# A change to a kernel

A Trainium2 kernel in raw Bass. Each change is traced through the code before it is run; then its result is given, and at the end why.

## The inputs

From the reference program:

~~~python
D_MODEL = 1024
BATCH = 1
SEQ = 512
DEPTH = 2
N_A_LAYERS = DEPTH // 2
N_B_LAYERS = DEPTH - N_A_LAYERS
CONV_WIDTH = 3
N_HEADS = 16
HEAD_DIM = D_MODEL // N_HEADS
N_KV_HEADS = 4
GQA_GROUP = N_HEADS // N_KV_HEADS
CMP_BLOCK = 32
CMP_STRIDE = 16
CMP_HIDDEN = 4 * HEAD_DIM
SEL_BLOCK = 64
SEL_TOP = 16
WINDOW = 512
Q_BLOCK = 128
N_EXPERTS = 16
N_GROUPS = 4
EXPERTS_PER_GROUP = N_EXPERTS // N_GROUPS
TOP_K = 2
D_FF_EXPERT = D_MODEL // 2
ALPHA = (2 * DEPTH) ** 0.25
BETA = (8 * DEPTH) ** -0.25
LN_EPS = 1e-5
NEG = -1e30
FORCE = 1e9
kernel_name = "hybrid_shortconv_nsa_yoco_moe"
_drawn_inputs = setup_inputs
def setup_inputs(seed: int = 0) -> dict:
    key = jax.random.key(seed)
    ks = jax.random.split(key, 24)
    f32 = jnp.float32
    D = D_MODEL
    nrm = lambda k, shape, s: jax.random.normal(k, shape, f32) * s
    gate_pattern = jnp.repeat(jnp.array([0.0, 0.0, 1.0, 0.0, 0.0, 1.0], f32), D)
    return {
        "x": nrm(ks[0], (BATCH, SEQ, D), 1.0),
        "c": nrm(ks[1], (BATCH, D), 1.0),
        "ada_w": nrm(ks[2], (DEPTH, D, 6 * D), 0.1 * D ** -0.5),
        "ada_b": gate_pattern[None, :] + nrm(ks[3], (DEPTH, 6 * D), 0.02),
        "ln_g": 1.0 + nrm(ks[4], (DEPTH, 2, D), 0.02),
        "ln_b": nrm(ks[5], (DEPTH, 2, D), 0.02),
        "conv_w_in": nrm(ks[6], (N_A_LAYERS, D, 3 * D), D ** -0.5),
        "conv_w": nrm(ks[7], (N_A_LAYERS, CONV_WIDTH, D), CONV_WIDTH ** -0.5),
        "conv_b": nrm(ks[8], (N_A_LAYERS, D), 0.02),
        "conv_w_out": nrm(ks[9], (N_A_LAYERS, D, D), BETA * D ** -0.5),
        "w_kv": nrm(ks[10], (D, 6 * N_KV_HEADS * HEAD_DIM), D ** -0.5),
        "cmp_pe": nrm(ks[11], (2, CMP_BLOCK, HEAD_DIM), 0.02),
        "cmp_w1": nrm(ks[12], (2, CMP_BLOCK * HEAD_DIM, CMP_HIDDEN), (CMP_BLOCK * HEAD_DIM) ** -0.5),
        "cmp_b1": nrm(ks[13], (2, CMP_HIDDEN), 0.02),
        "cmp_w2": nrm(ks[14], (2, CMP_HIDDEN, HEAD_DIM), CMP_HIDDEN ** -0.5),
        "cmp_b2": nrm(ks[15], (2, HEAD_DIM), 0.02),
        "w_qg": nrm(ks[16], (N_B_LAYERS, D, N_HEADS * HEAD_DIM + 3 * N_HEADS), D ** -0.5),
        "b_g": nrm(ks[17], (N_B_LAYERS, 3 * N_HEADS), 0.02),
        "w_o": nrm(ks[18], (N_B_LAYERS, N_HEADS * HEAD_DIM, D), BETA * (N_HEADS * HEAD_DIM) ** -0.5),
        "router_w": nrm(ks[19], (D, N_EXPERTS), D ** -0.5),
        "router_bias": nrm(ks[20], (N_EXPERTS,), 0.01),
        "w_gu": nrm(ks[21], (DEPTH, N_EXPERTS, D, 2 * D_FF_EXPERT), D ** -0.5),
        "w_down": nrm(ks[22], (DEPTH, N_EXPERTS, D_FF_EXPERT, D), BETA * D_FF_EXPERT ** -0.5),
    }
def setup_inputs(seed=0):
    import zlib
    import numpy as np
    out = dict(_drawn_inputs(seed))
    spreads = {}
    factors = {'cmp_pe': 13.681, 'cmp_b1': 5.288, 'cmp_b2': 4.704, 'b_g': 26.675}
    for name, (base, spread) in spreads.items():
        noise = np.random.default_rng([zlib.crc32(name.encode()), seed]).standard_normal(out[name].shape)
        drawn = base * np.exp(spread * noise) if base else spread * noise
        out[name] = __import__('jax').numpy.asarray(drawn.astype(out[name].dtype))
    for name, factor in factors.items():
        out[name] = (out[name] * factor).astype(out[name].dtype)
    return out
~~~

## The kernel

This version passes the check below. Parts that the changes do not touch are left out, as marked.

~~~python
from contextlib import ExitStack
import concourse.bass as bass
from concourse import mybir
F32 = mybir.dt.float32
F32R = mybir.dt.float32r
BF16 = mybir.dt.bfloat16
U32 = mybir.dt.uint32
ALU = mybir.AluOpType
ACT = mybir.ActivationFunctionType
AX_X = mybir.AxisListType.X
P = 128
BANK = 512
D = 1024
SEQ = 512
DEPTH = 2
KD = D // P
TT = SEQ // P
# ... lines 18 to 20 left out
NE, NG, EPG, FF = 16, 4, 4, 512
# ... lines 22 to 33 left out
def hybrid_trunk(nc, x, c, ada_w, ada_b, ln_g, ln_b, conv_w_in, conv_w, conv_b, conv_w_out,
# ... lines 35 to 57 left out
    with ExitStack() as ctx:
# ... lines 59 to 63 left out
        def at(name, shape, dt, offset):
            return nc.alloc_sbuf_tensor_at(name, shape, dt, offset=offset)
# ... lines 66 to 72 left out
        class Count:
            pool = {}
            def __init__(self, name, total=0):
                if name not in Count.pool:
                    Count.pool[name] = [sem(name), 0]
                self.sem, self.base = Count.pool[name]
                Count.pool[name][1] += total
            def at(self, value):
                return self.sem, self.base + value
# ... lines 82 to 85 left out
        KB = 1024
        X0 = region(16416)
        U0 = region(32 * KB)
        V0 = region(32 * KB)
        S0 = region(40 * KB + 128)
        A0 = region(12 * KB)
        rows = at("rows", [P, 3, D], F32, A0)
        ident = new("ident", [P, P], F32)
        identb = new("identb", [P, P], BF16)
        ones_col = new("ones_col", [P, 1], F32)
# ... lines 96 to 109 left out
        bcol = new("bcol", [P, KD], F32)
        rbias = new("rbias", [P, NE], F32)
        xt = at("xt", [P, TT, D], F32, X0)
        z = at("z", [P, 4, SEQ + 2], F32, X0)
# ... lines 114 to 119 stand in the diff
        acc = at("acc", [P, 2, D], F32, S0 + 16 * KB)
        bias0 = at("bias0", [P, D], F32, S0 + 24 * KB)
        modrow = at("modrow", [P, D], F32, S0 + 28 * KB)
        ada2 = at("ada2", [P, NADA, D], F32, w_lo_at)
        acc2 = at("acc2", [P, 4, D], F32, X0)
        us = at("us", [P, 2, D], F32, S0 + 32 * KB)
        arow = at("arow", [P, D], F32, S0)
        brow = at("brow", [P, D], F32, S0 + 4 * KB)
        mod_r = at("mod_r", [4 * KD, P], F32, S0 + 21 * KB)
        ytmp = at("ytmp", [P, 2, BANK], F32, S0 + 17 * KB)
        small_rows = at("small_rows", [P, P], F32, U0)
        bank = [ctx.enter_context(nc.psum_tensor(f"bank{i}", [P, BANK], F32)) for i in range(8)]
# ... lines 132 to 141 left out
        dve_step = sem("dve_step")
# ... lines 143 to 156 left out
        def row(key):
            return rows[:, row_slot(key), :]
# ... lines 159 to 163 left out
        def load_block(sp, b, src):
            if b >= NRAW:
                sp.wait_ge(blk_used, b - NRAW + 1)
            sp.dma_start(shape_block(raw[:, b % NRAW, :], src), src).then_inc(raw_in[b % NRAW], 16)
        def split_hi(act, b):
# ... lines 169 to 171 left out
            nc.scalar.activation(w_hi[:, b % NSPLIT, :], raw[:, b % NRAW, :], ACT.Copy).then_inc(hi_done, 1)
        def split_lo(dve, b):
            dve.wait_ge(hi_done, b + 1)
            s = b % NRAW
            nc.vector.tensor_tensor(w_lo[:, s, :], raw[:, s, :], w_hi[:, b % NSPLIT, :].bitcast(F32),
                                    ALU.subtract).then_inc(lo_done, 1)
        def mm3(o, lh, ll, rh, rl, start, stop):
            nc.tensor.matmul(o, lh, rl, start=start, stop=False)
            nc.tensor.matmul(o, ll, rh, start=False, stop=False)
            return nc.tensor.matmul(o, lh, rh, start=False, stop=stop)
        def link(eng, count, step, ins):
            ins.then_inc(step, 1)
            count[0] += 1
            eng.wait_ge(step, count[0])
        dve_n = [0]
        def small_loads(eng):
            eng.wait_ge(small_clear, 1)
            half_swap = cmp_pe.rearrange("i (a h) d -> (i a) h d", h=2)
            for dst, src in (
# ... lines 191 to 198 left out
                eng.dma_start(dst, src).then_inc(small_in, 16)
        N_SMALL = 8
        def constants(pool):
            nc.gpsimd.memset(ident[:], 0.0).then_inc(const_step, 1)
# ... lines 203 to 209 left out
            nc.gpsimd.tensor_copy(identb[:], ident[:]).then_inc(const_step, 1)
# ... lines 211 to 220 left out
        class AdaPass:
            def __init__(self, j0, j1, ring, accs, bias, row_, n_ring, n_acc):
                self.j0, self.j1, self.ring, self.accs, self.bias, self.row = j0, j1, ring, accs, bias, row_
                self.n_ring, self.n_acc = n_ring, n_acc
                n = j1 - j0
                self.loaded = [Count(f"ada{j0}_in{i}", 16 * n * KD // n_ring) for i in range(n_ring)]
                self.cleared = Count("ada_cleared", n if bias is None else 1)
                self.bias_in, self.mac = Count(f"ada{j0}_bias_in", 16 * n), Count("ada_mac", n * KD)
                self.summed, self.row_made, self.stored = (Count("mod_sum", n), Count("mod_row", 2 * n),
                                                           Count("mod_stored", 16 * n))
# ... lines 231 to 255 left out
        def row_load(pool, key):
            kind, l, v = key
            if kind == "mod":
                j = mod_order.index((l, v))
                mod_stored(pool, j)
                src = scratch["mods"][j, :]
            else:
                src = (ln_g if kind == "g" else ln_b)[l, v]
            if row_count(key):
                pool.wait_ge(row_used[row_slot(key)], row_count(key))
            pool.dma_start(row(key), src.partition_broadcast(P)).then_inc(row_in[row_slot(key)], 16)
# ... lines 267 to 270 left out
        def ada_macs(dve, s, t0, n):
            for t in range(t0, min(t0 + n, (s.j1 - s.j0) * KD)):
# ... lines 273 to 283 left out
                nc.vector.scalar_tensor_tensor(out=a, in0=s.ring[:, t % s.n_ring, :], scalar=silu_c[:, k:k + 1],
                                               in1=a if k or s.bias is None else s.bias[:], op0=ALU.mult,
                                               op1=ALU.add).then_inc(s.mac.sem, 1)
        def mod_sums(pe, s, j, banks):
# ... lines 288 to 291 left out
            for h in range(2):
                m = nc.tensor.matmul(banks[h][0:1, :], ones_col[:, 0:1],
                                     s.accs[:, n % s.n_acc, h * BANK:(h + 1) * BANK], start=True, stop=True)
            m.then_inc(s.summed.sem, 1)
        def mod_rows(act, s, j, banks):
            n = j - s.j0
            act.wait_ge(*s.summed.at(n + 1))
            if n >= 1:
                act.wait_ge(*s.stored.at(16 * n))
            dst = s.row[0:1, n % s.n_acc, :] if s.bias is None else s.row[0:1, :]
            for h in range(2):
# ... lines 303 to 313 stand in the diff
                n = 2 * i + h
                if n >= 4:
                    pe.wait_ge(*s.lo.at(n - 3))
                for q in range(4):
                    t = nc.tensor.transpose(bank[s.banks[n % 4]][:, q * P:(q + 1) * P],
                                            src[:, (4 * h + q) * P:(4 * h + q + 1) * P], ident[:])
                t.then_inc(s.turned.sem, 1)
        def turn_act(act, s, dst_hi, i):
            for h in range(2):
                n = 2 * i + h
                act.wait_ge(*s.turned.at(n + 1))
# ... lines 325 to 330 stand in the diff
                dve.wait_ge(*s.hi.at(n + 1))
                part = (slice(None), slice(4 * h, 4 * h + 4), slice(i * P, (i + 1) * P))
                nc.vector.tensor_tensor(dst_lo[part], bank[s.banks[n % 4]][:].rearrange("p (k t) -> p k t", k=4),
                                        dst_hi[part].bitcast(F32), ALU.subtract).then_inc(s.lo.sem, 1)
        def modulate(dve, s, l, sc, sh, i):
# ... lines 336 to 338 left out
            if i >= 2:
                dve.wait_ge(*s.turned.at(2 * (i - 1)))
# ... lines 341 to 344 left out
            m = nc.vector.tensor_tensor(u, u, row(("mod", l, sh)), ALU.add).then_inc(s.ready.sem, 1)
            if i == TT - 1:
                dve.wait_ge(*s.ready.at(TT))
                row_free(dve, ("mod", l, sc), ("mod", l, sh))
        class Norm:
            def __init__(self, l, w):
                self.l, self.w, self.gate = l, w, ("mod", l, (G1, G2)[w])
                (self.stat, self.root, self.coef, self.norm, self.gain, self.done) = (
                    Count("ln_" + n, TT) for n in ("stat", "root", "coef", "norm", "gain", "done"))
        def norm_stats(dve, s, i):
            for h in range(2):
                b = nc.vector.bn_stats(ln_stat[:, i, 6 * h:6 * h + 6], xt[:, i, h * BANK:(h + 1) * BANK])
                b.then_inc(dve_step, 1)
                dve_n[0] += 1
            dve.wait_ge(dve_step, dve_n[0])
# ... lines 360 to 370 left out
        def norm_apply(act, s, i):
            act.wait_ge(*s.coef.at(i + 1))
            nc.scalar.activation(xt[:, i, :], xt[:, i, :], ACT.Identity, bias=ln_mv[:, i, 4:5],
                                 scale=ln_mv[:, i, 3:4]).then_inc(s.norm.sem, 1)
        def norm_gain(dve, s, i):
            if i == 0:
                wait_row(dve, ("g", s.l, s.w))
            dve.wait_ge(*s.norm.at(i + 1))
            nc.vector.tensor_tensor(xt[:, i, :], xt[:, i, :], row(("g", s.l, s.w)), ALU.mult).then_inc(s.gain.sem, 1)
            if i == TT - 1:
                dve.wait_ge(*s.gain.at(TT))
# ... lines 382 to 389 left out
        def norm_shift(pool, s, i):
            if i == 0:
                wait_row(pool, ("b", s.l, s.w))
            pool.wait_ge(*s.gain.at(i + 1))
            nc.gpsimd.tensor_tensor(xt[:, i, :], xt[:, i, :], row(("b", s.l, s.w)), ALU.add).then_inc(s.done.sem, 1)
            if i == TT - 1:
                pool.wait_ge(*s.done.at(TT))
# ... lines 397 to 404 stand in the diff
                self.b0, self.mm, self.res = b0, Count("proj_mm", 2 * (TT - 1)), Count("proj_gated", 2 * TT)
        def proj_pe(pe, s, b0, free):
            for n in range(2):
                for kh in range(2):
# ... lines 409 to 416 left out
                    for i in range(TT):
                        if n == 1 and kh == 0 and i == TT - 1:
                            pe.wait_ge(*moes[0].pre.at(1))
# ... lines 420 to 427 left out
        def proj_residual(dve, s, ln, n, i):
# ... lines 429 to 439 left out
            nc.vector.scalar_tensor_tensor(out=xt[:, i, h], in0=xt[:, i, h], scalar=ALPHA, in1=y,
                                           op0=ALU.mult, op1=ALU.add).then_inc(s.res.sem, 1)
        conv_c, conv_z, conv_t, conv_v, conv_hi, conv_lo = (sem("conv_" + n) for n in ("c", "z", "t", "v", "hi", "lo"))
# ... lines 443 to 477 left out
        def conv_act(act):
            for b in range(N_CIN):
                g, kh = b // 2, b % 2
                half, part = g // 3, g % 3
                if kh == 1:
                    if part == 0:
                        for m in range(4):
# ... lines 485 to 487 left out
                            else:
                                act.wait_ge(*turn_u.turned.at(2 * TT))
                            nc.scalar.activation(ct[:, m, :], bank[m][:], ACT.Copy).then_inc(conv_c, 1)
# ... lines 491 to 497 left out
                    if part == 2:
                        for m in range(4):
                            q = 4 * half + m
                            act.wait_ge(conv_v, q + 1)
                            nc.scalar.activation(v_hi[:, q, :], ct[:, m, :], ACT.Copy).then_inc(conv_hi, 1)
# ... lines 503 to 508 left out
        def conv_dve(dve):
            for b in range(N_CIN):
# ... lines 511 to 526 left out
                if kh == 1 and part == 1:
                    for tap in (1, 0):
                        for m in range(4):
# ... lines 530 to 532 left out
                            t = nc.vector.scalar_tensor_tensor(
                                out=ct[:, m, :], in0=z[:, m, tap:tap + SEQ],
                                scalar=small[:, C_CW + 8 * tap + q:C_CW + 8 * tap + q + 1], in1=ct[:, m, :],
                                op0=ALU.mult, op1=ALU.add)
                            t.then_inc(dve_step, 1)
                            dve_n[0] += 1
                        dve.wait_ge(dve_step, dve_n[0])
                if kh == 1 and part == 2:
                    for m in range(4):
                        q = 4 * half + m
                        dve.wait_ge(conv_hi, q + 1)
                        nc.vector.tensor_tensor(v_lo[:, q, :], ct[:, m, :], v_hi[:, q, :].bitcast(F32),
                                                ALU.subtract).then_inc(conv_lo, 1)
# ... lines 546 to 560 stand in the diff
            split_lo(dve, b0 + NSPLIT)
            dve.wait_ge(*s.logit.at(1))
            nc.vector.tensor_copy(mod_cols[:].rearrange("p i k -> p (i k)"), bank[s.proj_banks[7]][:, 0:4 * KD]
                                  ).then_inc(s.pre.sem, 1)
            dve.wait_ge(*s.pre.at(1))
            dve.wait_ge(*s.pre_in.at(16 * 7))
            sc, sh, g, b = (mod_cols[:, i, :] for i in range(4))
            link(dve, dve_n, dve_step, nc.vector.scalar_tensor_tensor(out=acol[:], in0=sc, scalar=1.0, in1=g,
                                                                      op0=ALU.add, op1=ALU.mult))
            link(dve, dve_n, dve_step, nc.vector.scalar_tensor_tensor(out=bcol[:], in0=sc, scalar=1.0, in1=b,
# ... lines 571 to 576 stand in the diff
            nc.vector.scalar_tensor_tensor(out=arow[:], in0=row(("mod", l, SC2)), scalar=1.0, in1=row(("g", l, 0)),
                                           op0=ALU.add, op1=ALU.mult).then_inc(s.pre.sem, 1)
            link(dve, dve_n, dve_step, nc.vector.scalar_tensor_tensor(
                out=us[:, 0, :], in0=row(("mod", l, SC2)), scalar=1.0, in1=row(("b", l, 0)), op0=ALU.add, op1=ALU.mult))
            dve.wait_ge(*s.pre.at(4))
            row_free(dve, ("mod", l, SC2))
            nc.vector.tensor_tensor(brow[:], us[:, 0, :], brow[:], ALU.add).then_inc(s.pre.sem, 1)
            dve.wait_ge(x_back, 16 * TT * times)
# ... lines 585 to 592 stand in the diff
                if i >= 1:
                    norm_coef(dve, ln, i - 1)
                dve.wait_ge(*proj.res.at(TT + i + 1))
# ... lines 596 to 606 stand in the diff
            for v in (SC2, SH2):
                mod_stored(pool, mod_order.index((l, v)))
            row_load(pool, ("mod", l, SC2))
            row_load(pool, ("g", l, 0))
# ... lines 611 to 613 left out
            for i, src in enumerate((scratch["mods"][mod_order.index((l, SC2)), :],
                                     scratch["mods"][mod_order.index((l, SH2)), :], ln_g[l, 0], ln_b[l, 0])):
                pool.dma_start(mod_r[KD * i:KD * (i + 1), :], src.rearrange("(k p) -> k p", p=P)).then_inc(s.pre_in.sem, 16)
            pool.dma_start(rw[:], router_w.rearrange("(k p) n -> p k n", p=P)).then_inc(s.pre_in.sem, 16)
            pool.dma_start(rbias[:], router_bias.partition_broadcast(P)).then_inc(s.pre_in.sem, 16)
            row_load(pool, ("mod", l, G1))
            for i in range(TT):
                u = us[:, i % 2, :]
                pool.wait_ge(*s.ln0.norm.at(i + 1))
                pool.wait_ge(*s.pre.at(5))
                if i >= 2:
                    pool.wait_ge(*s.u_out[i % 2].at(16))
# ... lines 626 to 639 stand in the diff
        sg = at("sg", [P, FF], F32, V0 + 8 * KB)
        hh = at("hh", [P, FF], F32, V0 + 10 * KB)
        ye = at("ye", [P, 2, D], F32, V0 + 12 * KB)
        xe_hi = at("xe_hi", [P, 2, KD, P], F32R, S0)
        xe_lo = at("xe_lo", [P, 2, KD, P], F32R, S0 + 8 * KB)
        ht_hi = at("ht_hi", [P, 4, P], F32R, S0 + 16 * KB)
        ht_lo = at("ht_lo", [P, 4, P], F32R, S0 + 18 * KB)
        yg = at("yg", [P, 2 * TT, D], F32, U0)
        rat = [R0]
        def rnew(name, shape, dt=F32):
            n = 1
            for s in shape[1:]:
                n *= s
            here = rat[0]
            rat[0] += (n * (2 if dt == BF16 else 4) + 31) // 32 * 32
            assert rat[0] <= S0 + 30 * KB
# ... lines 656 to 663 stand in the diff
        oh1 = rnew("oh1", [P, TT, NE])
        oh2 = rnew("oh2", [P, TT, NE])
        pos = rnew("pos", [P, TT, NE])
        pairs = rnew("pairs", [P, TT * NG, 6])
# ... lines 668 to 678 left out
        longest_u = rnew("longest_u", [P, 1], U32)
        class Moe:
            def __init__(self, l):
                self.l, self.b0, self.ln, self.ln0 = l, B_MOE[l], norms[l, 1], norms[l, 0]
# ... lines 683 to 692 stand in the diff
                    "oh_made", "tok_mm", "tok_made", "xg_turned", "xe_hi_made", "xe_lo_made", "sg_made", "h_made",
                    "h_turned", "ht_hi_made", "ht_lo_made", "y_made")}
                (self.oh_made, self.tok_mm, self.tok_made, self.xg_turned, self.xe_hi_made, self.xe_lo_made,
                 self.sg_made, self.h_made, self.h_turned, self.ht_hi_made, self.ht_lo_made, self.y_made) = each.values()
                self.y_w1, self.res = Count("moe_y_w1", TT), Count("moe_res", TT)
                self.turn = (turn_moe0, turn_moe1)[l]
                self.u_out = [Count(f"moe_u_out{i}", 32) for i in range(2)]
                self.xg_in = [Count(f"moe_xg_in{i}", 8 * NE) for i in range(2)]
                self.y_out = [Count(f"moe_y_out{i}", 8 * NE) for i in range(2)]
                self.yg_in = [Count(f"moe_yg_in{i}", 32) for i in range(TT)]
        moes = [Moe(l) for l in range(DEPTH)]
        def bc(ap, shape, axis):
# ... lines 705 to 720 stand in the diff
            pe.wait_ge(*s.pre_in.at(16 * 7))
            nc.tensor.transpose(bank[s.proj_banks[7]][:, 0:4 * KD], mod_r[:], ident[0:4 * KD, 0:4 * KD]
# ... lines 723 to 733 stand in the diff
            V = nc.vector
            full, grp = [P, TT, NE], [P, TT, NG]
            dve.wait_ge(*s.logit.at(2))
            lg = bank[s.proj_banks[4]][:, 0:TT * NE].rearrange("p (i e) -> p i e", e=NE)
            go(V.tensor_reduce(col[:, 0, :], lg, AX_X, ALU.max))
            V.tensor_tensor(aff[:], lg, bc(col[:, 0, :], full, 2), ALU.subtract).then_inc(s.exp_in.sem, 1)
            dve.wait_ge(*s.expd.at(1))
            go(V.tensor_reduce(col[:, 1, :], aff[:], AX_X, ALU.add))
            go(V.reciprocal(col[:, 1, :], col[:, 1, :]))
            go(V.tensor_tensor(aff[:], aff[:], bc(col[:, 1, :], full, 2), ALU.mult))
            go(V.tensor_tensor(bia[:], aff[:], bc(rbias[:], full, 1), ALU.add))
# ... lines 745 to 763 left out
            V.tensor_tensor(chosen[:], oh1[:], oh2[:], ALU.add).then_inc(s.chose.sem, 1)
# ... lines 765 to 771 left out
            dve.wait_ge(*s.posd.at(1))
            go(V.tensor_copy(pos[:], bank[5][:, 0:TT * NE].rearrange("p (i e) -> p i e", e=NE)))
            go(V.tensor_scalar(tmp[:], chosen[:], -4096.0, 4096.0, ALU.mult, ALU.add))
            V.tensor_tensor(posm[:, 0:NE, :].rearrange("p e i -> p i e"), tmp[:], pos[:], ALU.add).then_inc(s.listed.sem, 1)
        def places_dve(dve, s):
            def go(ins):
                link(dve, dve_n, dve_step, ins)
# ... lines 779 to 787 left out
            V.tensor_reduce(longest[:], bank[5][:, TT * NE:(TT + 1) * NE], AX_X, ALU.max).then_inc(s.listed.sem, 1)
# ... lines 789 to 791 left out
            def go(ins):
                link(dve, dve_n, dve_step, ins)
# ... lines 794 to 800 left out
        def places_pe(pe, s):
            pe.wait_ge(*s.chose.at(1))
# ... lines 803 to 807 left out
            m.then_inc(s.posd.sem, 1)
        def after(eng, semaphore, value):
            if not isinstance(value, int) or value > 0:
                if isinstance(semaphore, Count):
                    semaphore, value = semaphore.at(value)
                eng.wait_ge(semaphore, value)
        def one_hot(dve, s, pair, p):
            after(dve, s.tok_mm, 2 * pair + p - 1)
            shape = [P, TT, P]
            nc.vector.tensor_tensor(oneh[:, p, :, :], bc(slots[:], shape, 1),
                                    bc(posm[:, 2 * pair + p, :], shape, 2), ALU.is_equal).then_inc(s.oh_made.sem, 1)
# ... lines 819 to 825 left out
        def list_dve(dve, s, pair, p):
            dve.wait_ge(*s.tok_mm.at(2 * pair + p + 1))
            after(dve, s.xg_in[p], 16 * pair)
            nc.vector.tensor_scalar(tok[:, p, :], bank[7][:, 0:1], bank[7][:, 1:2], None, ALU.add).then_inc(s.tok_made.sem, 1)
# ... lines 830 to 852 left out
        def rows_dve(dve, s, pair, p):
            dve.wait_ge(*s.xe_hi_made.at(2 * pair + p + 1))
            for h in range(2):
                m = nc.vector.tensor_tensor(xe_lo[:, p, 4 * h:4 * h + 4, :],
                                            bank[6 + h][:].rearrange("p (k t) -> p k t", k=4),
                                            xe_hi[:, p, 4 * h:4 * h + 4, :].bitcast(F32), ALU.subtract)
            m.then_inc(s.xe_lo_made.sem, 1)
# ... lines 860 to 878 left out
        def step_hi(act, s, pair, p, i):
            b, slot, used, hslot = step_block(s, pair, p, i)
            if not isinstance(b, int) or b < B_END:
                act.wait_ge(raw_in[slot], 16 * used + 16)
                act.wait_ge(blk_used, b - NSPLIT + 1)
                nc.scalar.activation(w_hi[:, hslot, :], raw[:, slot, :], ACT.Copy).then_inc(hi_done, 1)
        def step_lo(dve, s, pair, p, i):
            b, slot, _, hslot = step_block(s, pair, p, i)
            if not isinstance(b, int) or b < B_END:
                dve.wait_ge(hi_done, b + 1)
                nc.vector.tensor_tensor(w_lo[:, slot, :], raw[:, slot, :], w_hi[:, hslot, :].bitcast(F32),
                                        ALU.subtract).then_inc(lo_done, 1)
# ... lines 891 to 955 left out
        def expert_dve(dve, s, pair, p, last=False):
# ... lines 957 to 968 left out
            nc.vector.tensor_tensor(ht_lo[:], bank[6][:].rearrange("p (k t) -> p k t", k=4),
                                    ht_hi[:].bitcast(F32), ALU.subtract).then_inc(s.ht_lo_made.sem, 1)
# ... lines 971 to 992 left out
        over_w = at("over_w", [P, KD, D], F32, V0)
        over_wd = at("over_wd", [P, 4, D], F32, S0)
        over_ht = at("over_ht", [P, 4, P], F32, S0 + 16 * KB)
# ... lines 996 to 1002 stand in the diff
            def __init__(self, l):
                (self.weights_in, self.gate_up, self.silu, self.h, self.turned, self.ht, self.down,
                 self.added, self.step) = (
                    sem(f"over{l}_" + n) for n in ("weights_in", "gate_up", "silu", "h", "turned", "ht",
                                                   "down", "added", "step"))
        overs = [Over(l) for l in range(DEPTH)]
        def if_over(eng, s):
            eng.wait_ge(*s.listed.at(3))
            return eng.If(eng.value_load(longest_u[0:1, 0:1], min_val=0, max_val=SEQ) > LIMIT)
# ... lines 1012 to 1024 left out
        def over_pe(pe, s):
            o = overs[s.l]
            with if_over(pe, s):
                pe.wait_ge(*s.y_made.at(NE))
                with pe.Fori(0, NE) as e:
                    pe.wait_ge(o.weights_in, 32 * e + 32)
                    for i in range(TT):
# ... lines 1032 to 1042 left out
                        m.then_inc(o.turned, 1)
# ... lines 1044 to 1050 left out
        def over_act(act, s):
            o = overs[s.l]
            with if_over(act, s):
                with act.Fori(0, NE) as e:
                    for i in range(TT):
                        act.wait_ge(o.gate_up, TT * e + i + 1)
                        nc.scalar.activation(over_sg[:], bank[0][:], ACT.Silu).then_inc(o.silu, 1)
                        act.wait_ge(o.turned, TT * e + i + 1)
                        nc.scalar.activation(over_ht[:], bank[6][:].rearrange("p (k t) -> p k t", k=4), ACT.Copy
                                             ).then_inc(o.ht, 1)
        def over_dve(dve, s):
            o, n = overs[s.l], [0]
            def go(ins):
                link(dve, n, o.step, ins)
# ... lines 1065 to 1071 stand in the diff
                over_k_view = over_k[:].rearrange("p e i -> p i e")
                go(V.tensor_tensor(over_k_view, oh1[:], bc(prow[:, 0, :], [P, TT, NE], 2), ALU.mult))
                go(V.tensor_tensor(over_tmp[:], oh2[:], bc(prow[:, 1, :], [P, TT, NE], 2), ALU.mult))
                go(V.tensor_tensor(over_k_view, over_k_view, over_tmp[:], ALU.add))
# ... lines 1076 to 1089 left out
                dve.wait_ge(*s.ln0.done.at(TT))
# ... lines 1091 to 1095 left out
        def moe_sp(sp, s, next_blocks):
# ... lines 1097 to 1102 left out
            for i in range(TT):
                sp.wait_ge(*s.u_made.at(2 * i + 2))
# ... lines 1105 to 1112 left out
            for b, src in next_blocks:
                load_block(sp, b, src)
            over_sp(sp, s)
        def moe_pool(pool, s):
            for p in range(2):
# ... lines 1118 to 1126 stand in the diff
                    row_load(pool, ("g", s.l, 1))
                    row_load(pool, ("b", s.l, 1))
            for p in range(2):
                pool.wait_ge(*s.y_out[p].at(16 * PAIRS))
# ... lines 1131 to 1141 left out
        def moe_act(act, s):
            act.wait_ge(*s.exp_in.at(1))
            nc.scalar.activation(aff[:], aff[:], ACT.Exp).then_inc(s.expd.sem, 1)
# ... lines 1145 to 1148 left out
            for i in range(TT):
                act.wait_ge(*s.yg_in[i].at(32))
                nc.scalar.activation(yg[:, 2 * i, :], yg[:, 2 * i, :], ACT.Copy, scale=wpass[:, 0, i:i + 1]
# ... lines 1152 to 1157 left out
        def moe_dve(dve, s):
            route_dve(dve, s)
            dve.wait_ge(*s.listed.at(1))
            one_hot(dve, s, 0, 0)
# ... lines 1162 to 1169 stand in the diff
            for i in range(TT + 1):
                if i >= 1:
                    norm_coef(dve, s.ln, i - 1)
                if i < TT:
                    if i == 0:
                        wait_row(dve, s.ln.gate)
                        dve.wait_ge(*s.ln0.done.at(TT))
                    dve.wait_ge(*s.y_w1.at(i + 1))
                    y = yg[:, 2 * i, :]
                    link(dve, dve_n, dve_step, nc.vector.scalar_tensor_tensor(
                        out=y, in0=yg[:, 2 * i + 1, :], scalar=wpass[:, 1, i:i + 1], in1=y, op0=ALU.mult, op1=ALU.add))
                    link(dve, dve_n, dve_step, nc.vector.tensor_tensor(y, y, row(s.ln.gate), ALU.mult))
                    nc.vector.scalar_tensor_tensor(out=xt[:, i, :], in0=xt[:, i, :], scalar=ALPHA, in1=y,
                                                   op0=ALU.mult, op1=ALU.add).then_inc(s.res.sem, 1)
# ... lines 1184 to 1187 left out
                if i >= 1:
                    norm_gain(dve, s.ln, i - 1)
        def moe_pe(pe, s, proj):
            front_pe(pe, s, proj)
# ... lines 1192 to 1198 stand in the diff
            all_experts(pe, expert_pe, s)
            over_pe(pe, s)
        SEL, WIN = 0, 1
        HC = 2
        NC4 = NKV * NCMP
        VW = HD
        vsw = at("vsw", [P, 2, TT, NKV, VW], F32, S0)
        S1 = S0 + (2 * TT * NKV * VW * 4 + 31) // 32 * 32
        kct = at("kct", [P, 4, SEQ], F32, S1)
# ... lines 1208 to 1258 left out
        def kv_pe(pe):
            for i in range(TT):
                turn_pe(pe, turn_x, xt[:, i, :], i)
            pe.wait_ge(*turn_x.lo.at(2 * TT))
# ... lines 1263 to 1297 left out
        def kv_act(act):
            for i in range(TT):
                turn_act(act, turn_x, u_hi, i)
            for g in range(3):
                split_hi(act, B_KV + 2 * g + NSPLIT)
                if g == 0:
                    for m in range(4):
# ... lines 1305 to 1308 left out
                        nc.scalar.activation(kct[:, m, :], bank[m][:], ACT.Copy).then_inc(kv_copy, 1)
                elif g == 1:
                    flat_act(act, 0)
                if g:
                    for m in range(2):
                        act.wait_ge(kv_mm, 3 + 5 * (g - 1) + m + 1)
                        src = bank[((4, 5), (2, 3))[g - 1][m]]
# ... lines 1316 to 1322 left out
        def kv_dve(dve):
            for i in range(TT):
                turn_dve(dve, turn_x, u_hi, u_lo, i)
            for g in range(3):
                split_lo(dve, B_KV + 2 * g + NSPLIT)
                if g:
                    for m in range(2):
                        src = bank[((4, 5), (2, 3))[g - 1][m]]
# ... lines 1331 to 1339 left out
                    for i in range(TT):
# ... lines 1341 to 1344 left out
                        src = bank[((6, 7, 0, 1), (4, 5, 6, 7))[g - 1][i]]
                        nc.vector.tensor_copy(vsw[:, g - 1, i, :, :],
                                              src[:, 0:2 * P].rearrange("p (h d) -> p h d", d=HD)).then_inc(kv_v, 1)
# ... lines 1348 to 1369 left out
        def flat_act(act, i):
# ... lines 1371 to 1373 left out
            nc.scalar.activation(fl_hi[:], fl[:], ACT.Copy).then_inc(fl_hi_made, 1)
        def flat_lo_dve(dve, i):
            dve.wait_ge(fl_hi_made, i + 1)
            nc.vector.tensor_tensor(fl_lo[:], fl[:], fl_hi[:].bitcast(F32), ALU.subtract).then_inc(fl_lo_made, 1)
# ... lines 1378 to 1426 left out
        def cmp_dve(dve):
# ... lines 1428 to 1438 left out
            for o in range(2):
                nc.vector.tensor_tensor(kc2_lo[o * HD:(o + 1) * HD, :, 0:NCMP],
                                        kcf[0:HD, :].rearrange("p (h n) -> p h n", n=NCMP),
                                        kc2_hi[0:HD, :, 0:NCMP].bitcast(F32), ALU.subtract).then_inc(kc_made, 1)
            dve.wait_ge(kc_mm, 2)
            nc.vector.tensor_tensor(vc[0:NCMP, :, :], bank[5][0:NCMP, 0:NKV * HD].rearrange("p (h d) -> p h d", d=HD),
                                    bc(vb2[0:NCMP, :], [NCMP, NKV, HD], 1), ALU.add).then_inc(kc_made, 1)
        SCALE = HD ** -0.5
        def q_pe(pe):
# ... lines 1448 to 1450 left out
            pe.wait_ge(*turn_q.lo.at(2 * TT))
# ... lines 1452 to 1489 left out
        def q_heads_dve(dve, g, c_):
            for h in range(2):
                dve.wait_ge(q_hi, 4 * g + 2 * c_ + h + 1)
                part, other = slice(h * HD, (h + 1) * HD), slice((1 - h) * HD, (2 - h) * HD)
                nc.vector.scalar_tensor_tensor(out=q2[other, g % 2, 2 * c_ + h, :], in0=q_bank(g, c_)[part, :],
                                               scalar=SCALE, in1=q2[part, g % 2, 2 * c_ + h, :].bitcast(F32),
                                               op0=ALU.mult, op1=ALU.subtract).then_inc(q_lo, 1)
        def q_act(act):
            act.wait_ge(wg_in, 16)
            nc.scalar.activation(wg_hi[:], wg[:], ACT.Copy).then_inc(wg_hi_made, 1)
# ... lines 1500 to 1502 left out
            nc.scalar.activation(gate_t[0:3 * NH, :], bank[6][0:3 * NH, :], ACT.Copy).then_inc(gate_copied, 1)
# ... lines 1504 to 1508 left out
        def q_dve(dve):
            for i in range(TT + 1):
# ... lines 1511 to 1514 left out
                if i == 1:
                    dve.wait_ge(wg_hi_made, 1)
                    nc.vector.tensor_tensor(wg_lo[:], wg[:], wg_hi[:].bitcast(F32), ALU.subtract).then_inc(wg_lo_made, 1)
            dve.wait_ge(gate_turned, 1)
            dve.wait_ge(att_in, 16 * 3)
            nc.vector.tensor_tensor(gates[:].rearrange("p i h j -> p i (h j)"),
                                    bank[7][:, 0:TT * 48].rearrange("p (i n) -> p i n", n=48),
                                    bc(bg[:], [P, TT, 48], 1), ALU.add).then_inc(gate_sum, 1)
            dve.wait_ge(x_saved, 16 * TT)
            dve.wait_ge(*turn_q.turned.at(2 * TT))
# ... lines 1525 to 1540 left out
        def unit(u):
            g, j = divmod(u, NUG)
            step = (j - 1) // 2
# ... lines 1544 to 1573 left out
        def turn_pe_unit(pe, u):
# ... lines 1575 to 1578 left out
            for k in range(TT):
                src = prob_c[:, k, :, :].rearrange("p h n -> p (h n)") if is_cmp(u) else prob[:, n % 3, k * P:(k + 1) * P]
# ... lines 1581 to 1602 left out
        def o_hi_act(act, pair):
            act.wait_ge(att_v, 5 * pair + 5)
            nc.scalar.activation(v_chunk(pair, 0), bank[5 + pair % 2][:], ACT.Copy).then_inc(att_oh, 1)
# ... lines 1606 to 1633 left out
        def out_tile_pe(pe, n, kh, i):
# ... lines 1635 to 1644 left out
            if n == 1 and kh == 0 and i == TT - 1:
                pe.wait_ge(*moes[1].pre.at(1))
# ... lines 1647 to 1703 left out
        def probs_act(act, u):
# ... lines 1705 to 1714 left out
            nc.scalar.activation(dst, bank[3 + u % 2][:], ACT.Copy).then_inc(att_tc, 1)
# ... lines 1716 to 1793 left out
        def attention_pool(pool):
            pool.wait_ge(*turn_q.ready.at(TT))
# ... lines 1796 to 1819 left out
        def att_pool(pool):
            pool.wait_ge(*norms[0, 1].done.at(TT))
# ... lines 1822 to 1843 left out
        def att_sp(sp):
            for b in range(3, 6):
                load_block(sp, B_KV + b, kv[b])
            for i in range(TT):
                sp.wait_ge(*norms[0, 1].done.at(i + 1))
                sp.dma_start(scratch["x"][i * P:(i + 1) * P, :], xt[:, i, :]).then_inc(x_saved, 16)
# ... lines 1850 to 1860 left out
            for i in range(TT):
                sp.dma_start(xt[:, i, :], scratch["x"][i * P:(i + 1) * P, :]).then_inc(x_back, 16)
        block = ctx.enter_context(nc.Block())
        @block.sync
        def _(sp):
            for i in range(TT):
                sp.dma_start(xt[:, i, :], x[0, i * P:(i + 1) * P, :]).then_inc(x_in, 16)
# ... lines 1868 to 1873 left out
            for i in range(TT):
                sp.dma_start(xt[:, i, :], x[0, i * P:(i + 1) * P, :]).then_inc(x_back, 16)
# ... lines 1876 to 1878 left out
            for i in range(TT):
                sp.wait_ge(*norms[1, 1].done.at(i + 1))
                sp.dma_start(out[0, i * P:(i + 1) * P, :], xt[:, i, :]).then_inc(stored, 16)
# ... lines 1882 to 1915 left out
        def _(dve):
            nc.vector.memset(small_rows[:], 0.0).then_inc(small_clear, 1)
            nc.vector.memset(bias0[:], 0.0).then_inc(ada_a.cleared.sem, 1)
            nc.vector.memset(ones_col[:], 1.0).then_inc(const_v, 1)
# ... lines 1920 to 1932 left out
            dve.wait_ge(*turn_u.turned.at(2 * TT))
# ... lines 1934 to 1941 left out
        def _(pe):
            pe.wait_ge(const_step, N_CONST)
            pe.wait_ge(small_in, 16 * N_SMALL)
            nc.tensor.transpose(bank[0][:, 0:P], small_rows[:], ident[:]).then_inc(small_t, 1)
# ... lines 1946 to 1952 left out
            pe.wait_ge(*turn_u.lo.at(2 * TT))
# ... lines 1954 to 1959 left out
def kernel(**inputs):
# ... lines 1961 to 1970 left out
    scratch = {name: nc.dram_tensor(f"scratch_{name}", shape, F32, kind="Internal").ap() for name, shape in
# ... lines 1972 to 1976 left out
~~~

## The check

Each version is built for the chip and then run in the instruction-level simulator with its race detector on. The run must end, and the outputs must be finite and agree with the reference within bounds. A version can fail by a data race, a semaphore race, a deadlock, NaN or inf, wrong values, a read of memory that it has not written, or a refusal by the build. The simulator fills memory that was never written with NaN and refuses most reads of bytes that still belong to an earlier tile. The race detector takes semaphore waits and drains, with what follows from them, as order. Queue order serves between TensorE's matmuls and transposes, except in the row-tile case below; on another engine it does not order a compute instruction's write after an earlier compute instruction's read, whatever the distance. It also counts as data races, when nothing orders them, two engines on one PSUM bank and 32-partition quadrant, reads included; two matmuls from different row tiles of one tiling mode into one bank and quadrant; and two Pool instructions in which different Q7 cores both read or both write the same 16 partitions, the cores being counted from each operand's start partition. A wait on an engine's compute instruction covers its earlier compute instructions. Most reads of SBUF or PSUM bytes last written under another tensor's name are refused, padding included.

## Change 1, to the kernel above

~~~diff
--- before.py
+++ after.py
@@ -114,6 +114,7 @@
         ct = at("ct", [P, 4, SEQ], F32, X0 + 4 * (SEQ + 2) * 4)
         u_hi = at("u_hi", [P, KD, SEQ], F32R, U0)
         u_lo = at("u_lo", [P, KD, SEQ], F32R, U0 + 16 * KB)
+        u_t = at("u_t", [P, KD, SEQ], F32, U0 + 16 * KB)
         v_hi = at("v_hi", [P, KD, SEQ], F32R, V0)
         v_lo = at("v_lo", [P, KD, SEQ], F32R, V0 + 16 * KB)
         ada = at("ada", [P, NADA, D], F32, S0)
@@ -303,11 +304,11 @@
                 nc.scalar.activation(dst[:, h * BANK:(h + 1) * BANK], banks[h][0:1, :],
                                      ACT.Copy).then_inc(s.row_made.sem, 1)
         class Turn:
-            def __init__(self, ready=None, banks=(4, 5, 6, 7)):
+            def __init__(self, ready=None, banks=(4, 5, 6, 7), split=True):
                 self.banks = banks
                 self.ready = ready or Count("turn_ready", TT)
                 self.turned = Count("turn_turned", 2 * TT)
-                self.hi, self.lo = Count("turn_hi", 2 * TT), Count("turn_lo", 2 * TT)
+                self.hi, self.lo = Count("turn_hi", 2 * TT), Count("turn_lo", 2 * TT * split)
         def turn_pe(pe, s, src, i):
             pe.wait_ge(*s.ready.at(i + 1))
             for h in range(2):
@@ -325,6 +326,16 @@
                 nc.scalar.activation(dst_hi[:, 4 * h:4 * h + 4, i * P:(i + 1) * P],
                                      bank[s.banks[n % 4]][:].rearrange("p (k t) -> p k t", k=4),
                                      ACT.Copy).then_inc(s.hi.sem, 1)
+        def turn_pe_plain(pe, s, src, i):
+            pe.wait_ge(*s.ready.at(i + 1))
+            for h in range(2):
+                n = 2 * i + h
+                if n >= 4:
+                    pe.wait_ge(*s.hi.at(n - 3))
+                for q in range(4):
+                    t = nc.tensor.transpose(bank[s.banks[n % 4]][:, q * P:(q + 1) * P],
+                                            src[:, (4 * h + q) * P:(4 * h + q + 1) * P], ident[:])
+                t.then_inc(s.turned.sem, 1)
         def turn_dve(dve, s, dst_hi, dst_lo, i):
             for h in range(2):
                 n = 2 * i + h
@@ -397,8 +408,8 @@
                 row_free(pool, ("b", s.l, s.w))
         norms = {(l, w): Norm(l, w) for l in range(DEPTH) for w in range(2)}
         turn_u, turn_moe0, turn_x, turn_q, turn_moe1 = (
-            Turn(), Turn(norms[0, 0].norm, (0, 1, 2, 3)), Turn(norms[0, 1].done), Turn(),
-            Turn(norms[1, 0].norm, (0, 1, 2, 7)))
+            Turn(), Turn(norms[0, 0].norm, (0, 1, 2, 3), False), Turn(norms[0, 1].done), Turn(),
+            Turn(norms[1, 0].norm, (0, 1, 2, 7), False))
         class Proj:
             def __init__(self, tag, b0, banks):
                 self.banks = banks
@@ -546,15 +557,13 @@
         def front_act(act, s, b0):
             for b in range(b0, b0 + 2):
                 split_hi(act, b + NSPLIT)
-            act.wait_ge(*s.pre.at(3))
-            nc.scalar.activation(rw_hi[:], rws[:], ACT.Copy).then_inc(s.rw_hi_made.sem, 1)
             split_hi(act, b0 + 2 + NSPLIT)
             for i in range(TT):
                 norm_root(act, s.ln0, i)
                 norm_apply(act, s.ln0, i)
                 if i >= 1:
-                    turn_act(act, s.turn, u_hi, i - 1)
-            turn_act(act, s.turn, u_hi, TT - 1)
+                    turn_act(act, s.turn, u_t, i - 1)
+            turn_act(act, s.turn, u_t, TT - 1)
             split_hi(act, b0 + 3 + NSPLIT)
         def front_dve(dve, s, proj, b0, times):
             l, ln = s.l, s.ln0
@@ -571,6 +580,10 @@
                                                                       op0=ALU.add, op1=ALU.mult))
             nc.vector.tensor_tensor(bcol[:], bcol[:], sh, ALU.add).then_inc(s.pre.sem, 1)
             nc.vector.tensor_tensor(rws[:], rw[:], bc(acol[:], [P, KD, NE], 2), ALU.mult).then_inc(s.pre.sem, 1)
+            dve.wait_ge(*s.pre.at(2))
+            link(dve, dve_n, dve_step, nc.vector.tensor_tensor(rwb[:], rw[:], bc(bcol[:], [P, KD, NE], 2), ALU.mult))
+            nc.vector.tensor_reduce(rwb_sum[:], rwb[:].rearrange("p k e -> p e k"), AX_X, ALU.add
+                                    ).then_inc(s.rwb_made.sem, 1)
             wait_row(dve, ("mod", l, SC2))
             wait_row(dve, ("g", l, 0))
             wait_row(dve, ("b", l, 0))
@@ -585,8 +598,6 @@
             split_lo(dve, b0 + 1 + NSPLIT)
             for i in range(TT):
                 proj_residual(dve, proj, ln, 0, i)
-            dve.wait_ge(*s.rw_hi_made.at(1))
-            nc.vector.tensor_tensor(rw_lo[:], rws[:], rw_hi[:].bitcast(F32), ALU.subtract).then_inc(s.rw_lo_made.sem, 1)
             split_lo(dve, b0 + 2 + NSPLIT)
             for i in range(TT):
                 proj_residual(dve, proj, ln, 1, i)
@@ -596,11 +607,7 @@
                 norm_stats(dve, ln, i)
                 if i == TT - 1:
                     row_free(dve, ln.gate)
-                if i >= 2:
-                    turn_dve(dve, s.turn, u_hi, u_lo, i - 2)
             norm_coef(dve, ln, TT - 1)
-            turn_dve(dve, s.turn, u_hi, u_lo, TT - 2)
-            turn_dve(dve, s.turn, u_hi, u_lo, TT - 1)
             split_lo(dve, b0 + 3 + NSPLIT)
         def front_pool(pool, s):
             l = s.l
@@ -626,14 +633,11 @@
                 nc.gpsimd.tensor_tensor(u, xt[:, i, :], arow[:], ALU.mult).then_inc(s.u_made.sem, 1)
                 pool.wait_ge(*s.u_made.at(2 * i + 1))
                 nc.gpsimd.tensor_tensor(u, u, brow[:], ALU.add).then_inc(s.u_made.sem, 1)
-        def x_tile_pool(pool, s, i, step):
-            if step == 0:
-                pool.wait_ge(*s.turn.turned.at(2 * (i + 1)))
-                pool.wait_ge(*s.u_made.at(2 * i + 2))
-                nc.gpsimd.tensor_tensor(xt[:, i, :], xt[:, i, :], row(("g", s.l, 0)), ALU.mult).then_inc(s.ln0.gain.sem, 1)
-            else:
-                pool.wait_ge(*s.ln0.gain.at(i + 1))
-                nc.gpsimd.tensor_tensor(xt[:, i, :], xt[:, i, :], row(("b", s.l, 0)), ALU.add).then_inc(s.ln0.done.sem, 1)
+        def x_rows_dve(dve, s, i):
+            dve.wait_ge(*s.u_made.at(2 * i + 2))
+            nc.vector.tensor_tensor(xt[:, i, :], xt[:, i, :], row(("g", s.l, 0)), ALU.mult).then_inc(s.ln0.gain.sem, 1)
+            dve.wait_ge(*s.ln0.gain.at(i + 1))
+            nc.vector.tensor_tensor(xt[:, i, :], xt[:, i, :], row(("b", s.l, 0)), ALU.add).then_inc(s.ln0.done.sem, 1)
         PAIRS = NE // 2
         R0 = S0 + 24 * KB
         xg = at("xg", [P, 2, D], F32, V0)
@@ -656,8 +660,8 @@
             return at(name, shape, dt, here)
         rw = at("rw", [P, KD, NE], F32, S0 + 30 * KB)
         rws = at("rws", [P, KD, NE], F32, S0 + 30 * KB + 512)
-        rw_hi = at("rw_hi", [P, KD, NE], F32R, S0 + 30 * KB + 1024)
-        rw_lo = at("rw_lo", [P, KD, NE], F32R, S0 + 30 * KB + 1536)
+        rwb = at("rwb", [P, KD, NE], F32, S0 + 30 * KB + 1024)
+        rwb_sum = at("rwb_sum", [P, NE], F32, S0 + 30 * KB + 1536)
         aff = rnew("aff", [P, TT, NE])
         bia = rnew("bia", [P, TT, NE])
         tmp = rnew("tmp", [P, TT, NE])
@@ -683,10 +687,8 @@
                 self.proj_banks = ((0, 1, 2, 3, 4, 5, 6, 7), (0, 1, 2, 7, 3, 4, 5, 6))[l]
                 self.pre_in, self.pre, self.u_made = Count("moe_pre_in", 16 * 7), Count("moe_pre", 5), Count("moe_u_made", 2 * TT)
                 self.u, self.y = scratch[f"u{l}"], scratch[f"y{l}"]
-                once = {n: Count("moe_" + n, 1) for n in ("rw_hi_made", "rw_lo_made", "exp_in",
-                                                           "expd", "chose", "posd")}
-                (self.rw_hi_made, self.rw_lo_made, self.exp_in, self.expd, self.chose,
-                 self.posd) = once.values()
+                once = {n: Count("moe_" + n, 1) for n in ("rwb_made", "exp_in", "expd", "chose", "posd")}
+                self.rwb_made, self.exp_in, self.expd, self.chose, self.posd = once.values()
                 self.listed, self.logit = Count("moe_listed", 3), Count("moe_logit", 2)
                 self.over_done = Count("moe_over_done", 1)
                 each = {n: Count("moe_" + n, NE) for n in (
@@ -705,16 +707,16 @@
             return ap.unsqueeze(axis).to_broadcast(shape)
         def router_pe(pe, s, proj, i):
             if i == 0:
-                pe.wait_ge(*s.rw_lo_made.at(1))
-                pe.wait_ge(*s.pre.at(2))
+                pe.wait_ge(*s.pre.at(3))
+                pe.wait_ge(*s.rwb_made.at(1))
                 pe.wait_ge(*proj.res.at(TT + 1))
             o = bank[s.proj_banks[4]][:, i * NE:(i + 1) * NE]
             t = slice(i * P, (i + 1) * P)
+            nc.tensor.matmul(o, ones_col[:, 0:1].to_broadcast([P, P]), rwb_sum[:], start=True, stop=False)
             for k in range(KD):
-                nc.tensor.matmul(o, bcol[:, k:k + 1].to_broadcast([P, P]), rw[:, k, :], start=(k == 0), stop=False)
-            pe.wait_ge(*s.turn.lo.at(2 * (i + 1)))
-            for k in range(KD):
-                m = mm3(o, u_hi[:, k, t], u_lo[:, k, t], rw_hi[:, k, :], rw_lo[:, k, :], start=False, stop=(k == KD - 1))
+                if k % 4 == 0:
+                    pe.wait_ge(*s.turn.hi.at(2 * i + k // 4 + 1))
+                m = nc.tensor.matmul(o, u_t[:, k, t], rws[:, k, :], start=False, stop=(k == KD - 1))
             if i == TT - 1:
                 m.then_inc(s.logit.sem, 1)
         def cols_pe(pe, s):
@@ -723,11 +725,11 @@
                                 ).then_inc(s.logit.sem, 1)
         def front_pe(pe, s, proj):
             pe.wait_ge(*proj.res.at(TT))
-            turn_pe(pe, s.turn, xt[:, 0, :], 0)
+            turn_pe_plain(pe, s.turn, xt[:, 0, :], 0)
+            router_pe(pe, s, proj, 0)
             for i in range(1, TT):
-                turn_pe(pe, s.turn, xt[:, i, :], i)
-                router_pe(pe, s, proj, i - 1)
-            router_pe(pe, s, proj, TT - 1)
+                turn_pe_plain(pe, s.turn, xt[:, i, :], i)
+                router_pe(pe, s, proj, i)
         def route_dve(dve, s):
             def go(ins):
                 link(dve, dve_n, dve_step, ins)
@@ -996,7 +998,7 @@
         over_sg = at("over_sg", [P, FF], F32, S0 + 18 * KB)
         over_h = at("over_h", [P, FF], F32, S0 + 20 * KB)
         over_y = at("over_y", [P, TT, D], F32, U0)
-        over_u = at("over_u", [P, KD, SEQ], F32, U0 + 16 * KB)
+        over_u = u_t
         over_k = at("over_k", [P, NE, TT], F32, S0 + 22 * KB)
         over_tmp = at("over_tmp", [P, TT, NE], F32, S0 + 22 * KB + 512)
         class Over:
@@ -1065,7 +1067,6 @@
             V = nc.vector
             with if_over(dve, s):
                 dve.wait_ge(blk_used, s.b0 + EBLK * NE)
-                go(V.tensor_tensor(over_u[:], u_hi[:].bitcast(F32), u_lo[:].bitcast(F32), ALU.add))
                 go(V.tensor_tensor(over_u[:], over_u[:], bc(acol[:], [P, KD, SEQ], 2), ALU.mult))
                 go(V.tensor_tensor(over_u[:], over_u[:], bc(bcol[:], [P, KD, SEQ], 2), ALU.add))
                 go(V.tensor_tensor(prow[:], wk[:], wpass[:], ALU.subtract))
@@ -1118,9 +1119,7 @@
                 pool.wait_ge(*s.u_out[p].at(32))
             for e in range(NE):
                 gather(pool, s, e // 2, e % 2)
-                if 1 <= e <= 2 * TT:
-                    x_tile_pool(pool, s, (e - 1) // 2, (e - 1) % 2)
-                if e == 2 * TT:
+                if e == 2:
                     row_load(pool, ("mod", s.l, G2))
                     pool.wait_ge(*s.ln0.done.at(TT))
                     row_free(pool, ("g", s.l, 0), ("b", s.l, 0))
@@ -1162,8 +1161,12 @@
             one_hot(dve, s, 0, 1)
             list_dve(dve, s, 0, 0)
             list_dve(dve, s, 0, 1)
+            x_rows_dve(dve, s, 0)
+            x_rows_dve(dve, s, 1)
+            rows_dve(dve, s, 0, 0)
+            x_rows_dve(dve, s, 2)
+            x_rows_dve(dve, s, 3)
             places_dve(dve, s)
-            rows_dve(dve, s, 0, 0)
             begin_dve(dve, s)
             all_experts(dve, expert_dve, s)
             over_dve(dve, s)
@@ -1192,7 +1195,7 @@
             places_pe(pe, s)
             list_pe(pe, s, 0, 0)
             list_pe(pe, s, 0, 1)
-            pe.wait_ge(*s.turn.lo.at(2 * TT))
+            pe.wait_ge(*s.turn.hi.at(2 * TT))
             pe.wait_ge(*s.tok_made.at(2))
             rows_pe(pe, s, 0, 0)
             begin_pe(pe, s)
~~~

### Trace

1. The hunks in order.
- `u_t` is F32, [P,8,512], at `U0 + 16 * KB`, on `u_lo`'s bytes.
- `Turn` gains `split`, so `turn_lo` totals 2*TT*split.
- `turn_pe_plain` gates bank reuse on `hi`.
- Both MoE turns take `split=False`.
- `front_act` drops `rw_hi` and copies to `u_t`.
- `front_dve` adds `rwb` and `rwb_sum`, and drops `rw_lo` and three `turn_dve` calls.
- `x_tile_pool` on Pool becomes `x_rows_dve` on Vector.
- `rwb` and `rwb_sum` replace `rw_hi` and `rw_lo` in place.
- The counts `rw_hi_made` and `rw_lo_made` become `rwb_made`.
- `router_pe` becomes one ones-matmul and eight fp32 matmuls per tile; `front_pe` routes tile i right after turning it.
- `over_u` is `u_t`, and its sum is gone.
- `moe_pool` loads the G2 row at e = 2.
- `moe_dve` places four `x_rows_dve` calls and moves `places_dve` after `rows_dve`.
- `moe_pe` waits on `hi` instead of `lo`.

2. Semaphore bases. `2 * TT * False` is 0. The `turn_lo` bases become u 0, moe0 8, x 8, q 16, moe1 24. Increments come only from `turn_dve` on u, x and q, eight each, so `turn_x.lo.at(8)` is 16 and is met by x's last one. A leftover printed wait on a MoE turn's `lo` would hang; `turn_pe` waits on it, but both MoE calls now use `turn_pe_plain`, and `moe_pe` moved to `hi`. `turn_hi` keeps 8 per turn with ACT still giving 8. `moe_rwb_made` totals 1 per layer with one increment each. Consistent.

3. Turn banks. For n = 0..3 there is no wait on `hi` in `turn_pe_plain`, but `pe.wait_ge(*proj.res.at(TT))` precedes. For n = 4, `hi.at(1)` says ACT has read n = 0's bank; for n = 7, `hi.at(4)` covers n = 3. ACT is now the only reader of these banks, so `hi` is the right release. The last four copies are covered by the router's `hi.at(2*3+1+1)` = 8 before anything later on TensorE.

4. Does the new `front_pe` order deadlock? Router 0 waits `hi.at(1)` and `hi.at(2)`. ACT issues `turn_act(0)` after `norm_apply(1)`, which needs `coef` 2, hence Vector's `norm_stats(1)` after `proj.res.at(TT+2)`. That residual rests on projection matmuls, which `proj_pe` loops through before the front of layer 0; the caller's lines are left out, but tile 0's own norm already needs the second-half projection. Vector no longer waits on `hi` inside that loop. Router 3 waits `hi` 7 and 8 from the trailing `turn_act(act, s.turn, u_t, TT - 1)`, which waits only on `turned` 8, issued before router 3. No cycle.

5. Bytes of `u_t`. ACT writes k 0..3 and 4..7 for each 128-column slice, so all 8x512 values come to carry the name `u_t`; router i reads each half of slice i only after ACT's copy of that half. Earlier `u_lo` readers are TensorE matmuls and its writers are Vector. ACT waits on `turned`, which covers earlier TensorE work, and on `coef`, which covers earlier Vector work. Attention's tenants of U0 are left out; these same two waits cover the two engines there.

6. Overflow path. `over_u` now reads `u_t` directly, with `blk_used` at `s.b0 + EBLK * NE`. TensorE's counts come after its router reads, and its router came after ACT's copies. The old sum read `u_lo` at that same moment, in bytes that `over_y` (16 KiB from U0) ends just short of. The value is also the same: hi + lo was the transposed normalised x.

7. Router algebra and operands. Wanted is sum over d of (xn*acol + bcol)*rw. `rws` is rw*acol. `rwb` is [P,8,16]; the view "p k e -> p e k" reduced on X gives [P,16], the sum over k. An all-ones stationary sums partitions and repeats the result on 128 output rows. Start is true on that matmul and false on the eight that follow. The PSUM page of the Trainium skill says a start clears bits and not data over the whole bank, so tile i's start leaves tile i-1's finished columns readable. Stationary and moving operands are both F32 from SBUF, 128 partitions. Right.

8. Readiness of the new operands. `pre` counts mod_cols 1, bcol 2, rws 3. Vector waits `pre.at(2)` before `rwb` reads `bcol`, and `link` completes `rwb` before the reduce. TensorE waits `pre.at(3)` and `rwb_made.at(1)`. `ones_col` is memset by Vector and is already used by `mod_sums`, whose wait lines are left out. `rw` is behind `pre_in.at(16 * 7)`.

9. Space under `rwb`. It takes S0+31 KiB for 512 bytes, and `rwb_sum` 64 bytes at S0+31.5 KiB. `modrow` spans S0+28 to 32 KiB, which also contains `rws`. `rws` is written by Vector just before, inside the same second half of `modrow`, so the same order holds for both. `rnew` asserts an end at S0+30 KiB and `us` begins at S0+32 KiB; nothing printed lands on them before the router. Attention's own names there are left out.

10. `x_rows_dve` drops the wait on `turned`. Could Vector overwrite `xt` while TensorE still transposes it? `route_dve` comes first in `moe_dve` and holds `dve.wait_ge(*s.logit.at(2))`, raised by tile 3's last matmul, after all transposes. Pool's read of tile i is behind `u_made.at(2 * i + 2)`, and that Pool work followed `norm.at(i + 1)`. Between the product and the sum stands `gain.at(i + 1)`. Rows g and b were awaited in `front_dve`. All accesses to `xt` are ordered.

11. Pool at e = 2. It loads G2, waits `ln0.done.at(TT)`, then frees g and b. `done` 4 is Vector's last read of b, and g's reads are earlier on that engine, so refilling the slots is safe. G2's slot rule is left out, but its load still precedes the free of g and b. For progress: `done` needs `rows_dve(0, 0)`, which needs `xe_hi_made` 1, which needs gather 0, issued two trips earlier. Gather 2 may need Vector's list for pair 1, which comes after the x rows on Vector, and x rows do not need gather 2. No loop. `moe_pool` has u finished before its first gather.

12. The moved `places_dve`. It reads bank 5, columns 64 to 80, and formerly preceded `xe_lo_made` 1. TensorE used to learn through that count that bank 5 was read. Does TensorE now write bank 5 after only `xe_lo_made` 1? `rows_pe(0, 0)` fills banks 6 and 7. Which banks `begin_pe` and the first gate/up matmuls take is left out. A down projection into bank 5 would need `ht_lo_made`, raised in `expert_dve` after `places_dve`, which closes that case. The gate/up case cannot be closed from print. Nor does a printed wait on `listed` 2 or 3 precede `xe_hi_made`; `listed.at(3)` is read in `if_over`, at the end.

13. Count `ln_done` now has Vector adding for norms (l,0) and Pool for (l,1). Pool's layer-0 second norm adds only after it has itself waited `ln0.done.at(TT)`. Vector's layer-1 adds come after layer 0 is long finished, through attention. `ln_gain` is raised by Vector alone. No value can be reached by the wrong adder.

14. Weighing. No printed line yields a fault. The residual doubts are bank 5 after the `places_dve` move, then unseen tenants under `rwb`. The riskiest new access is Vector's write of `xt` without `turned`, closed by `dve.wait_ge(*s.logit.at(2))`. The forecast is a pass, with a bank 5 race as the likeliest alternative.

Verdict before the run: it passes the check (chance of passing: 76 in 100).

### Result

The version passed the check. It also gave the right result on a Trainium2 chip.

## Why change 1 passed

A near version deadlocked:

~~~text
DeadlockException: Deadlock detected!
simulate(): machine quiescent with 37 timeline(s) still parked — deadlock:
  core 0 I-1116: parked on SemWait { wait: SyncWait { sync_type: semaphore, id: 108, ant_name: Some("blk_used"), wait_mode: sem_ge_imm, wait_value: Some(118), wait_reg: None }, receive_overhead_ns: 8 }
  core 0 I-2108: parked on SemWait { wait: SyncWait { sync_type: semaphore, id: 149, ant_name: Some("turn_turned"), wait_mode: sem_ge_imm, wait_value: Some(21), wait_reg: None }, receive_overhead_ns: 8 }
[cut]
~~~

From that version to this one:

~~~diff
--- before.py
+++ after.py
@@ -305,9 +305,9 @@
                                      ACT.Copy).then_inc(s.row_made.sem, 1)
         class Turn:
-            def __init__(self, ready=None, banks=(4, 5, 6, 7)):
+            def __init__(self, ready=None, banks=(4, 5, 6, 7), split=True):
                 self.banks = banks
                 self.ready = ready or Count("turn_ready", TT)
                 self.turned = Count("turn_turned", 2 * TT)
-                self.hi, self.lo = Count("turn_hi", 2 * TT), Count("turn_lo", 2 * TT)
+                self.hi, self.lo = Count("turn_hi", 2 * TT), Count("turn_lo", 2 * TT * split)
         def turn_pe(pe, s, src, i):
             pe.wait_ge(*s.ready.at(i + 1))
@@ -409,6 +409,6 @@
         norms = {(l, w): Norm(l, w) for l in range(DEPTH) for w in range(2)}
         turn_u, turn_moe0, turn_x, turn_q, turn_moe1 = (
-            Turn(), Turn(norms[0, 0].norm, (0, 1, 2, 3)), Turn(norms[0, 1].done), Turn(),
-            Turn(norms[1, 0].norm, (0, 1, 2, 7)))
+            Turn(), Turn(norms[0, 0].norm, (0, 1, 2, 3), False), Turn(norms[0, 1].done), Turn(),
+            Turn(norms[1, 0].norm, (0, 1, 2, 7), False))
         class Proj:
             def __init__(self, tag, b0, banks):
~~~

Easiest to break was the shared `turn_lo` semaphore. The change removes every `turn_dve` call for the two MoE turns, yet `Count.__init__` still adds each turn's total to the next turn's base. `2 * TT * split`, with `False` passed to both MoE turns, makes their totals 0, so the bases are u 0, moe0 8, x 8, q 16, moe1 24.

The near version lacks exactly those lines, so `turn_x` starts at base 16. In `turn_pe`, n = 4 waits `s.lo.at(n - 3)`, which becomes 17. Only u's 8 and x's first 4 subtractions can arrive, making 12, so TensorE stops. `turn_turned` keeps bases 0, 8, 16, and ACT's `act.wait_ge(*s.turned.at(n + 1))` for n = 4 in `turn_x` is 16 + 5 = 21: the message's parked wait. The `blk_used` wait for 118 is likely a weight-block wait stalled downstream. In this version the same wait asks for 9, which x's first subtraction meets.

The rule comes from the code: a base must equal the increments that really precede it. The near version on a chip: not run.

The trace in hindsight. Step 2 decided it: it recounted the `turn_lo` bases and found 16 for `turn_x.lo.at(8)`, met by x's last subtraction. It did not run the earlier wait at n = 4, where the near version stuck.



Steps 5, 9 and 12 rested partly on left-out lines, as did the progress parts of 4 and 11. The simulator pass settles its own doubts there: no race on bank 5 after `places_dve` moved, no race or refused read from another tenant of the bytes of `rwb` or `u_t`, no row-slot deadlock at `e == 2`. The chip run shows only a right result.

To carry over. When a change removes the increments of one user of a counter whose bases accumulate over several users, set that user's declared total to match and recompute the first wait of the next user.
